# PEER gate spreading moved to token-paired F16 one-hot tiles on the Vector engine, with a new pacing of expert blocks against it

A Trainium2 kernel in Tile, reviewed for correctness before it was run.

## The reference

~~~python
import math
import jax, jax.numpy as jnp
from jax import lax
import numpy as np
D_MODEL = 2048
BATCH = 1
SEQ = 256
DEPTH = 1
HEAD_DIM = 128
ATTN_HEADS = 8
ATTN_KV_HEADS = 2
ATTN_GROUP = ATTN_HEADS // ATTN_KV_HEADS
WINDOW = 128
ATTN_BLOCK = 128
N_BUCKETS = 32
MAX_DISTANCE = 128
DN_HEADS = 8
DN_KEY_DIM = 128
DN_VAL_DIM = 128
CONV_WIDTH = 5
DN_CHUNK = 64
MIX_WIDTH = ATTN_HEADS * HEAD_DIM + DN_HEADS * DN_VAL_DIM
PEER_HEADS = 8
PEER_NKEYS = 128
PEER_EXPERTS = PEER_NKEYS * PEER_NKEYS
PEER_QDIM = 256
PEER_HALF = PEER_QDIM // 2
PEER_TOPK = 16
PEER_BLOCK = 128
DEEPNORM_ALPHA = (2.0 * DEPTH) ** 0.25
DEEPNORM_BETA = (8.0 * DEPTH) ** -0.25
LN_EPS = 1e-5
RMS_EPS = 1e-6
SPLIT_SIZES = (ATTN_HEADS * HEAD_DIM, ATTN_KV_HEADS * HEAD_DIM, ATTN_KV_HEADS * HEAD_DIM,
               DN_HEADS * DN_KEY_DIM, DN_HEADS * DN_KEY_DIM, DN_HEADS * DN_VAL_DIM, DN_HEADS * DN_VAL_DIM,
               2 * DN_HEADS, 2 * DN_HEADS)
IN_WIDTH = int(sum(SPLIT_SIZES))
SPLIT_POINTS = tuple(int(c) for c in np.cumsum(SPLIT_SIZES)[:-1])
CONV_CH = 2 * DN_HEADS * DN_KEY_DIM + DN_HEADS * DN_VAL_DIM
kernel_name = "hymba_swa_gdn_peer_deepnorm"
def _layer_norm(x, g, b):
    xf = x.astype(jnp.float32)
    mu = jnp.mean(xf, axis=-1, keepdims=True)
    var = jnp.mean(jnp.square(xf - mu), axis=-1, keepdims=True)
    return ((xf - mu) * lax.rsqrt(var + LN_EPS) * g.astype(jnp.float32) + b.astype(jnp.float32)).astype(x.dtype)
def _l2norm(t):
    return t * lax.rsqrt(jnp.sum(t * t, axis=-1, keepdims=True) + RMS_EPS)
def _t5_bucket(rel):
    nb = N_BUCKETS // 2
    max_exact = nb // 2
    ret = jnp.where(rel > 0, nb, 0)
    n = jnp.abs(rel)
    large = max_exact + (jnp.log(jnp.maximum(n, 1).astype(jnp.float32) / max_exact)
                         / math.log(MAX_DISTANCE / max_exact) * (nb - max_exact)).astype(jnp.int32)
    large = jnp.minimum(large, nb - 1)
    return ret + jnp.where(n < max_exact, n, large)
def _window_attention(q, k, v, sink, rel_bias):
    B, S = q.shape[0], q.shape[1]
    nb = S // ATTN_BLOCK
    qb = q.reshape(B, nb, ATTN_BLOCK, ATTN_KV_HEADS, ATTN_GROUP, HEAD_DIM)
    def band(t):
        tp = jnp.pad(t, ((0, 0), (ATTN_BLOCK, ATTN_BLOCK), (0, 0), (0, 0)))
        parts = [tp[:, o * ATTN_BLOCK: o * ATTN_BLOCK + S].reshape(B, nb, ATTN_BLOCK, ATTN_KV_HEADS, HEAD_DIM)
                 for o in range(3)]
        return jnp.concatenate(parts, axis=2)
    kb, vb = band(k), band(v)
    rel = jnp.arange(3 * ATTN_BLOCK)[None, :] - jnp.arange(ATTN_BLOCK)[:, None] - ATTN_BLOCK
    bias = rel_bias[_t5_bucket(rel)]
    bias = jnp.transpose(bias, (2, 0, 1)).reshape(ATTN_KV_HEADS, ATTN_GROUP, ATTN_BLOCK, 3 * ATTN_BLOCK)
    kpos = (jnp.arange(nb)[:, None] - 1) * ATTN_BLOCK + jnp.arange(3 * ATTN_BLOCK)[None, :]
    mask = (jnp.abs(rel) <= WINDOW)[None] & ((kpos >= 0) & (kpos < S))[:, None, :]
    s = (jnp.einsum('bnqhgd,bnkhd->bnhgqk', qb, kb).astype(jnp.float32) * (HEAD_DIM ** -0.5)
         + bias.astype(jnp.float32))
    s = jnp.where(mask[None, :, None, None], s, -jnp.inf)
    sk = sink.astype(jnp.float32).reshape(1, 1, ATTN_KV_HEADS, ATTN_GROUP, 1, 1)
    m = jnp.maximum(jnp.max(s, axis=-1, keepdims=True), sk)
    p = jnp.exp(s - m)
    den = jnp.sum(p, axis=-1, keepdims=True) + jnp.exp(sk - m)
    o = jnp.einsum('bnhgqk,bnkhd->bnqhgd', (p / den).astype(v.dtype), vb)
    return o.reshape(B, S, ATTN_HEADS * HEAD_DIM)
def _short_conv(x, w):
    pad = CONV_WIDTH // 2
    y = lax.conv_general_dilated(x, w[:, None, :].astype(x.dtype), window_strides=(1,),
                                 padding=((pad, pad),), dimension_numbers=('NWC', 'WIO', 'NWC'),
                                 feature_group_count=x.shape[-1])
    return jax.nn.silu(y)
def _chunk_gated_delta(q, k, v, g, beta):
    B, H, S, Dk = q.shape
    Dv = v.shape[-1]
    C = DN_CHUNK
    N = S // C
    chunks = lambda t: t.reshape((B, H, N, C) + t.shape[3:])
    q = chunks(q * (Dk ** -0.5))
    k = chunks(k)
    v = chunks(v)
    beta = chunks(beta)
    g = jnp.cumsum(chunks(g), axis=-1)
    incl = jnp.tril(jnp.ones((C, C), bool))
    strict = jnp.tril(jnp.ones((C, C), bool), -1)
    diff = g[..., :, None] - g[..., None, :]
    decay = jnp.where(incl, jnp.exp(jnp.where(incl, diff, 0.0)), 0.0)
    kb = k * beta[..., None]
    L = jnp.where(strict, jnp.einsum('bhnid,bhnjd->bhnij', kb, k) * decay, 0.0)
    eye = jnp.eye(C, dtype=L.dtype)
    T = lax.linalg.triangular_solve(L + eye, jnp.broadcast_to(eye, L.shape), left_side=True,
                                    lower=True, unit_diagonal=True)
    u = T @ (v * beta[..., None])
    w = T @ (kb * jnp.exp(g)[..., None])
    A = jnp.einsum('bhnid,bhnjd->bhnij', q, k) * decay
    qg = q * jnp.exp(g)[..., None]
    kd = k * jnp.exp(g[..., -1:] - g)[..., None]
    gl = jnp.exp(g[..., -1])
    def step(state, inp):
        qg_i, kd_i, u_i, w_i, A_i, gl_i = inp
        v_new = u_i - w_i @ state
        o = qg_i @ state + A_i @ v_new
        state = state * gl_i[..., None, None] + jnp.einsum('bhck,bhcv->bhkv', kd_i, v_new)
        return state, o
    xs = tuple(jnp.moveaxis(t, 2, 0) for t in (qg, kd, u, w, A, gl))
    _, o = lax.scan(step, jnp.zeros((B, H, Dk, Dv), q.dtype), xs)
    return jnp.moveaxis(o, 0, 2).reshape(B, H, S, Dv)
def _deltanet(dq, dk, dv, dz, dbeta, da, conv_w, a_log, dt_bias, norm_w):
    B, S = dq.shape[0], dq.shape[1]
    f32 = jnp.float32
    qkv = _short_conv(jnp.concatenate([dq, dk, dv], axis=-1), conv_w)
    q, k, v = jnp.split(qkv, [DN_HEADS * DN_KEY_DIM, 2 * DN_HEADS * DN_KEY_DIM], axis=-1)
    heads = lambda t, d: t.reshape(B, S, DN_HEADS, d).transpose(0, 2, 1, 3).astype(f32)
    q = _l2norm(heads(q, DN_KEY_DIM))
    k = _l2norm(heads(k, DN_KEY_DIM))
    v = heads(v, DN_VAL_DIM)
    beta = jax.nn.sigmoid(dbeta.astype(f32)).reshape(B, S, 2, DN_HEADS).transpose(2, 0, 3, 1)
    a = da.astype(f32).reshape(B, S, 2, DN_HEADS).transpose(2, 0, 3, 1)
    g = -jnp.exp(a_log.astype(f32))[:, None, :, None] * jax.nn.softplus(a + dt_bias.astype(f32)[:, None, :, None])
    o_fwd = _chunk_gated_delta(q, k, v, g[0], beta[0])
    flip = lambda t: jnp.flip(t, axis=2)
    o_bwd = flip(_chunk_gated_delta(flip(q), flip(k), flip(v), flip(g[1]), flip(beta[1])))
    o = (o_fwd + o_bwd).transpose(0, 2, 1, 3)
    o = o * lax.rsqrt(jnp.mean(o * o, axis=-1, keepdims=True) + RMS_EPS) * norm_w.astype(f32)
    z = dz.reshape(B, S, DN_HEADS, DN_VAL_DIM).astype(f32)
    return (o * jax.nn.silu(z)).reshape(B, S, DN_HEADS * DN_VAL_DIM).astype(dq.dtype)
def _peer(h, wq, keys, u, v):
    B, S, D = h.shape
    T = B * S
    t = h.reshape(T, D)
    q = (t @ wq).reshape(T, PEER_HEADS, 2, PEER_HALF)
    s = jnp.einsum('thpd,pkd->thpk', q, keys).astype(jnp.float32)
    sv, si = lax.top_k(s, PEER_TOPK)
    cand = (sv[:, :, 0, :, None] + sv[:, :, 1, None, :]).reshape(T, PEER_HEADS, PEER_TOPK * PEER_TOPK)
    cidx = (si[:, :, 0, :, None] * PEER_NKEYS + si[:, :, 1, None, :]).reshape(T, PEER_HEADS, PEER_TOPK * PEER_TOPK)
    top_s, top_c = lax.top_k(cand, PEER_TOPK)
    eidx = jnp.take_along_axis(cidx, top_c, axis=-1).reshape(T, PEER_HEADS * PEER_TOPK)
    gate = jax.nn.softmax(top_s, axis=-1).reshape(T, PEER_HEADS * PEER_TOPK).astype(h.dtype)
    nblk = T // PEER_BLOCK
    def block(args):
        tb, ib, gb = args
        act = jax.nn.gelu(jnp.einsum('tpd,td->tp', u[ib], tb), approximate=False)
        return jnp.einsum('tp,tpd->td', act * gb, v[ib])
    out = lax.map(block, (t.reshape(nblk, PEER_BLOCK, D),
                          eidx.reshape(nblk, PEER_BLOCK, PEER_HEADS * PEER_TOPK),
                          gate.reshape(nblk, PEER_BLOCK, PEER_HEADS * PEER_TOPK)))
    return out.reshape(B, S, D)
def _layer(x, w_in, conv_w, a_log, dt_bias, dn_norm_w, attn_sink, rel_bias, w_out,
           ln1_g, ln1_b, peer_wq, peer_keys, peer_u, peer_v, ln2_g, ln2_b):
    B, S = x.shape[0], x.shape[1]
    proj = x @ w_in
    aq, ak, av, dq, dk, dv, dz, dbeta, da = jnp.split(proj, SPLIT_POINTS, axis=-1)
    attn = _window_attention(aq.reshape(B, S, ATTN_HEADS, HEAD_DIM),
                             ak.reshape(B, S, ATTN_KV_HEADS, HEAD_DIM),
                             av.reshape(B, S, ATTN_KV_HEADS, HEAD_DIM), attn_sink, rel_bias)
    dn = _deltanet(dq, dk, dv, dz, dbeta, da, conv_w, a_log, dt_bias, dn_norm_w)
    mix = jnp.concatenate([attn, dn], axis=-1) @ w_out
    h = _layer_norm(DEEPNORM_ALPHA * x + mix, ln1_g, ln1_b)
    return _layer_norm(DEEPNORM_ALPHA * h + _peer(h, peer_wq, peer_keys, peer_u, peer_v), ln2_g, ln2_b)
def setup_inputs(seed: int = 0) -> dict:
    key = jax.random.key(seed)
    ks = jax.random.split(key, 17)
    f32 = jnp.float32
    nrm = lambda k, shape, scale: jax.random.normal(k, shape, f32) * scale
    x = nrm(ks[0], (BATCH, SEQ, D_MODEL), 1.0)
    w_in = nrm(ks[1], (DEPTH, D_MODEL, IN_WIDTH), D_MODEL ** -0.5)
    conv_w = nrm(ks[2], (DEPTH, CONV_WIDTH, CONV_CH), CONV_WIDTH ** -0.5)
    a_log = jnp.log(jax.random.uniform(ks[3], (DEPTH, 2, DN_HEADS), f32, 1.0, 16.0))
    dt = jnp.exp(jax.random.uniform(ks[4], (DEPTH, 2, DN_HEADS), f32, math.log(1e-3), math.log(1e-1)))
    dt_bias = dt + jnp.log(-jnp.expm1(-dt))
    dn_norm_w = 1.0 + nrm(ks[5], (DEPTH, DN_VAL_DIM), 0.02)
    attn_sink = nrm(ks[6], (DEPTH, ATTN_HEADS), 0.5)
    rel_bias = nrm(ks[7], (N_BUCKETS, ATTN_HEADS), 0.5)
    w_out = nrm(ks[8], (DEPTH, MIX_WIDTH, D_MODEL), MIX_WIDTH ** -0.5 * DEEPNORM_BETA)
    ln1_g = 1.0 + nrm(ks[9], (DEPTH, D_MODEL), 0.02)
    ln1_b = nrm(ks[10], (DEPTH, D_MODEL), 0.02)
    peer_wq = nrm(ks[11], (DEPTH, D_MODEL, PEER_HEADS * PEER_QDIM), D_MODEL ** -0.5)
    peer_keys = nrm(ks[12], (DEPTH, 2, PEER_NKEYS, PEER_HALF), PEER_HALF ** -0.5)
    peer_u = nrm(ks[13], (DEPTH, PEER_EXPERTS, D_MODEL), D_MODEL ** -0.5)
    peer_v = nrm(ks[14], (DEPTH, PEER_EXPERTS, D_MODEL), DEEPNORM_BETA * PEER_HEADS ** -0.5)
    ln2_g = 1.0 + nrm(ks[15], (DEPTH, D_MODEL), 0.02)
    ln2_b = nrm(ks[16], (DEPTH, D_MODEL), 0.02)
    return {"x": x, "w_in": w_in, "conv_w": conv_w, "a_log": a_log, "dt_bias": dt_bias,
            "dn_norm_w": dn_norm_w, "attn_sink": attn_sink, "rel_bias": rel_bias, "w_out": w_out,
            "ln1_g": ln1_g, "ln1_b": ln1_b, "peer_wq": peer_wq, "peer_keys": peer_keys,
            "peer_u": peer_u, "peer_v": peer_v, "ln2_g": ln2_g, "ln2_b": ln2_b}
def reference(x, w_in, conv_w, a_log, dt_bias, dn_norm_w, attn_sink, rel_bias, w_out,
              ln1_g, ln1_b, peer_wq, peer_keys, peer_u, peer_v, ln2_g, ln2_b):
    for l in range(DEPTH):
        x = _layer(x, w_in[l], conv_w[l], a_log[l], dt_bias[l], dn_norm_w[l], attn_sink[l], rel_bias,
                   w_out[l], ln1_g[l], ln1_b[l], peer_wq[l], peer_keys[l], peer_u[l], peer_v[l],
                   ln2_g[l], ln2_b[l])
    return x
_drawn_inputs = setup_inputs
def setup_inputs(seed=0):
    import zlib
    import numpy as np
    out = dict(_drawn_inputs(seed))
    spreads = {}
    factors = {'dn_norm_w': 7.108, 'attn_sink': 41.436, 'ln2_g': 7.541, 'ln2_b': 7.966, 'rel_bias': 4.424}
    for name, (base, spread) in spreads.items():
        noise = np.random.default_rng([zlib.crc32(name.encode()), seed]).standard_normal(out[name].shape)
        drawn = base * np.exp(spread * noise) if base else spread * noise
        out[name] = __import__('jax').numpy.asarray(drawn.astype(out[name].dtype))
    for name, factor in factors.items():
        out[name] = (out[name] * factor).astype(out[name].dtype)
    return out
~~~

## The kernel before

This version passed the check below.

Parts that the change does not touch are left out, as marked.

~~~python
from contextlib import ExitStack
import numpy as np
import concourse.bass as bass
from concourse import mybir
F32 = mybir.dt.float32
F32R = mybir.dt.float32r
BF16 = mybir.dt.bfloat16
F16 = mybir.dt.float16
U32 = mybir.dt.uint32
AF = mybir.ActivationFunctionType
ALU = mybir.AluOpType
AX = mybir.AxisListType
PSUM = bass.MemoryType.PSUM
DRAM = bass.MemoryType.DRAM
P = 128
T = 256
TB = 2
D = 2048
KT = 16
AH = 8
KVH = 2
DH = 8
ALPHA = 2.0 ** 0.25
LN_EPS = 1e-5
RMS_EPS = 1e-6
QK_SCALE = 128.0 ** -0.5
NEG = -1e30
GATE = 2.0 ** 14
NJ = 128
JH = 64
AHEAD = 200
ORDER = [0, 1, 4, 5, 2, 6, 7, 3]
LAST = {3: 0, 6: 4, 7: 7}
GROUP = 8
XP = [(0, 1), (1, 3), (4, 4), (8, 4), (12, 4)]
WAV = [(0, 1), (1, 3), (4, 3), (7, 3), (10, 3), (13, 3)]
WARM = 12
WARM1 = 10
UP = 2
DECAYS = {(1, 1): (2, 3), (2, 1): (3, 4), (3, 1): (4, 5), (3, 4): (5, 6), (4, 1): (6, 8)}
EXPS = {(2, 4): (2, 4), (4, 4): (4, 8)}
DEEP = 8
LATE = 4
HOLD = 4
HELD = 4
JS = [*range(JH, NJ), *range(JH)]
HF = NJ - HELD
CUTS = [[(0, 512, 0), (1024, 1536, 1), (512, 1024, 0), (1536, 2048, 1)],
        [(1664, 2048, 1), (0, 640, 0), (640, 1280, 0), (1280, 1664, 0)]]
def build(tc, a, dbg=None):
# ... lines 51 to 53 left out
    with ctx:
        base = ctx.enter_context(tc.tile_pool(name="base", bufs=1))
        stm = ctx.enter_context(tc.tile_pool(name="stm", bufs=2))
        sml = ctx.enter_context(tc.tile_pool(name="sml", bufs=2))
        psum = ctx.enter_context(tc.tile_pool(name="psum", bufs=4, space=PSUM))
        dram = ctx.enter_context(tc.tile_pool(name="dram", bufs=1, space=DRAM))
        def gps():
            t = psum.tile([P, 512], F32, tag="g", name="gps", bufs=2)
# ... lines 62 to 66 left out
        def cps():
            t = psum.tile([P, 512], F32, tag="c", name="cps", bufs=4)
            return t
        def sps():
            t = psum.tile([P, 512], F32, tag="s", name="sps", bufs=2)
# ... lines 72 to 76 left out
        def stream(src, w=512, into=None):
            n = src.shape[1]
            raw = stm.tile([P, 1024], F32, tag="raw", name="raw", bufs=3)
            nc.sync.dma_start(raw[:, :n], src)
            parts = []
            for c in range(0, n, w):
                if into:
                    hi, lo = (t[:, c // w] for t in into)
                else:
                    hi = depth[0].tile([P, 512], F32R, tag="hi", name="hi", bufs=depth[1])
                    lo = depth[0].tile([P, 512], F32R, tag="lo", name="lo", bufs=depth[1])
# ... lines 88 to 95 left out
        def stationary(src):
            for half in range(2):
                parts = stream(src[half])
                for k in range(8):
                    hi, lo = parts[k // 4]
                    c = slice(k % 4 * P, k % 4 * P + P)
                    yield half * 8 + k, hi[:, c], lo[:, c]
        def block(src, m2):
            ps = fps()
            for kt, hi, lo in stationary(src):
                big = lambda s, e: nc.tensor.matmul(ps, hi, m2[:, kt].rearrange("p a t -> p (a t)"), start=s, stop=e)
                small = lambda: nc.tensor.matmul(ps[:, :T], lo, m2[:, kt, 0], start=False, stop=False)
                if kt < KT - 1:
                    big(kt == 0, False)
# ... lines 110 to 123 left out
        def narrow(src, m2):
            gen = pieces(src, m2)
            while True:
                try:
                    next(gen)
                except StopIteration as e:
                    return e.value
        def w_out_mms(acc, parts, p, first, last, tbs=(0, 1)):
            for c, (hi, lo) in enumerate(parts):
                for tb in tbs:
                    r = slice(tb * P, tb * P + P)
                    for j, (n, w) in enumerate(((0, hi), (0, lo), (1, hi))):
                        nc.tensor.matmul(acc[tb], mix2[:, p * 2 + c, n, r], w, start=first and c + j == 0,
# ... lines 137 to 141 left out
        def gather(ps, out):
            tmp = uw.tile([P, T], F32, tag="tmp", name="tmp")
            nc.scalar.activation(tmp, ps[:, T:], AF.Copy)
            nc.vector.tensor_add(out, ps[:, :T], tmp)
        ident = base.tile([P, P], F32)
        nc.gpsimd.dma_start(ident, a["c_ident"])
        mhalf = base.tile([P, 4], F32)
        nc.vector.memset(mhalf, -0.5)
        def scales(st):
            mv = sml.tile([P, 2], F32, tag="mv", name="mv")
            nc.vector.bn_aggr(mv, st)
            ve = sml.tile([P, 1], F32, tag="ve", name="ve")
            nc.vector.tensor_scalar_add(ve, mv[:, 1:2], LN_EPS)
            rs = sml.tile([P, 1], F32, tag="rs", name="rs")
            nc.gpsimd.tensor_tensor(rs, ve, mhalf[:, :1], op=ALU.pow)
            nb = sml.tile([P, 1], F32, tag="nb", name="nb")
            nc.vector.scalar_tensor_tensor(nb, mv[:, 0:1], -1.0, rs, op0=ALU.mult, op1=ALU.mult)
            return rs, nb, mv[:, 0:1]
        mpool = ctx.enter_context(tc.tile_pool(name="mpool", bufs=1))
        x2 = mpool.tile([P, KT, 2, T], F32R, tag="m2", name="x2")
        hnat_d = dram.tile([T, D], F32)
        fd = dram.tile([AH, 511], F32)
        fw_d = dram.tile([AH, P, 512], F32)
        lsc = dram.tile([DH, 4, 4, 32, 32], F32)
        xsc = dram.tile([DH, 4, 4, 32, 32], F32)
        V = nc.vector
        G = nc.gpsimd
        with tc.tile_pool(name="mixp", bufs=1) as mixp:
            mix2 = mixp.tile([P, KT, 2, T], F32R)
            with tc.tile_pool(name="fc", bufs=1) as fc, tc.tile_pool(name="fw", bufs=2) as fw:
                def big(name):
                    t = fw.tile([P, 8, P], F32, tag="big", name=name, bufs=4)
# ... lines 174 to 181 left out
                rest = fw.tile([P, 512], BF16, tag="c2", name="rest", bufs=5)
# ... lines 183 to 186 left out
                avs = fc.tile([P, TB, KVH, P], F32)
                ba = fc.tile([P, TB, 32], F32)
# ... lines 189 to 191 left out
                for m, (k0, n) in enumerate(WAV):
# ... lines 193 to 197 left out
                    for k, (hi, lo) in enumerate(parts):
                        kt = k0 + k
                        c = slice(0, 288)
                        for tb in range(TB):
                            r = slice(tb * P, tb * P + P)
                            nc.tensor.matmul(pav[tb][:, :288], x2[:, kt, 0, r], hi[:, c], start=kt == 0, stop=False)
                            nc.tensor.matmul(pav[tb][:, :288], x2[:, kt, 0, r], lo[:, c], start=False, stop=False)
# ... lines 205 to 210 left out
                cst = fc.tile([P, 801], F32)
                nc.sync.dma_start(cst, a["consts"])
                sel = fc.tile([96, 32], BF16)
                nc.gpsimd.dma_start(sel, a["c_sel"])
                cut = np.cumsum([0, 16, 16, 2 * P, 120, 3 * P, 1, AH])
                part = [cst[:, i:j] for i, j in zip(cut[:-1], cut[1:])]
                dtb, nea, nw, sink = part[0], part[1], part[5], part[6]
                negm, lvl = (part[i].rearrange("p (n i) -> p n i", i=P) for i in (2, 4))
                tri = fw.tile([P, 2, P], F32, tag="c2", name="tri", bufs=5)
                nc.gpsimd.dma_start(tri, a["c_tri"])
                cw = part[3].rearrange("p (n i) -> p n i", i=5)
                ones = fw.tile([P, P], F32, tag="c2", name="ones", bufs=5)
                V.memset(ones, 1.0)
                relb = fc.tile([33, AH], F32)
                nc.gpsimd.dma_start(relb[:32], a["rel_bias"])
                V.memset(relb[32:33], NEG)
                def gt(name):
                    t = fc.tile([P, TB, 16], F32, name=name)
                    return t
                def gw(name):
                    t = fw.tile([P, TB, 16], F32, tag="t1", name=name, bufs=8)
                    return t
                b16 = lambda t: t[:, None, :].to_broadcast([P, TB, 16])
                beta = gt("beta")
                nc.scalar.activation(beta, ba[:, :, 0:16], AF.Exp, scale=-1.0)
# ... lines 236 to 258 left out
                at = fc.tile([P, DH, 4, P], F32)
                lm = fc.tile([P, DH, 4, P], F32)
                kqs = fc.tile([P, DH, TB, 2, P], F32)
                rvs = fc.tile([P, DH, TB, P], F32)
                brks = fc.tile([P, DH, TB, 2], F32)
                ris = fc.tile([P, DH, 2, TB], F32)
                rqs = fc.tile([P, DH, TB], F32)
                pads = []
                for i in range(2):
                    t = fc.tile([P, T + 4], F32, name=f"pad{i}")
# ... lines 269 to 271 left out
                def decay(h):
                    pd = cps()
                    for m in range(4):
                        r = h * 4 + m
                        nc.tensor.matmul(pd[:, m * P:m * P + P], sel[:, r:r + 1].to_broadcast([96, P]), grow,
                                         start=True, stop=True)
                    for tb in range(TB):
                        for d in range(2):
                            m = tb * 2 + d
                            col = gc[:, tb, d * 8 + h:d * 8 + h + 1]
                            V.scalar_tensor_tensor(at[:, h, m], pd[:, m * P:m * P + P], col, negm[:, d],
                                                   op0=ALU.subtract, op1=ALU.add)
                            if d:
                                V.scalar_tensor_tensor(lm[:, h, m], pd[:, m * P:m * P + P], col, negm[:, 0],
                                                       op0=ALU.subtract, op1=ALU.subtract)
                def decay_exp(h0, h1):
                    nc.scalar.activation(at[:, h0:h1], at[:, h0:h1], AF.Exp)
                    for h in range(h0, h1):
                        nc.scalar.activation(lm[:, h, 1::2], lm[:, h, 1::2], AF.Exp, scale=-1.0)
                split = lambda x: x.rearrange("p (b t) -> p b t", b=TB)
                m4 = lambda t: t.rearrange("p (b d) i -> p b d i", b=TB)
                def conv(i, h, out):
                    pad = pads[(h * 3 + i) % 2]
                    nc.scalar.activation(pad[:, 2:T + 2], narrow(a["wT"][10 + i * 8 + h], x2), AF.Copy)
                    ch = i * 8 + h
                    cv = fw.tile([P, T], F32, tag="t1", name="cv", bufs=8)
# ... lines 298 to 302 left out
                def prepare(h):
                    kq = kqs[:, h]
                    vt = fw.tile([P, TB, P], F32, tag="t1", name="vt", bufs=8)
# ... lines 306 to 311 left out
                    ss = fw.tile([P, 2, TB], F32, tag="ss", name="ss")
# ... lines 313 to 328 left out
                    rk = fw.tile([P, TB], F32, tag="rk", name="rk")
# ... lines 330 to 332 left out
                    brk = brks[:, h]
                    G.tensor_tensor(brk, beta[:, :, h::8], ri[:, 0, :, None].to_broadcast([P, TB, 2]), op=ALU.mult)
                    nbrk = fw.tile([P, TB, 2], F32, tag="nbrk", name="nbrk")
                    V.tensor_scalar_mul(nbrk, brk, -1.0)
# ... lines 337 to 343 left out
                    for tb in range(TB):
                        for d in range(2):
                            m = tb * 2 + d
                            V.scalar_tensor_tensor(lm[:, h, m], gr[:, tb, 0], nbrk[:, tb, d:d + 1],
                                                   lm[:, h, m] if d else at[:, h, m], op0=ALU.mult, op1=ALU.mult)
                    V.tensor_mul(m4(at[:, h]), gr[:, :, 1:2].to_broadcast([P, TB, 2, P]), m4(at[:, h]))
                    if h in LAST:
                        h0 = LAST[h]
                        for b in range(4):
                            r = slice(b * 32, b * 32 + 32)
                            nc.sync.dma_start(lsc[h0:h + 1, :, b].rearrange("h m r c -> r (h m) c"),
                                              lm[r, h0:h + 1, :, r].rearrange("r h m c -> r (h m) c"))
                def substitute(h0):
                    hs = slice(h0, h0 + GROUP)
                    n = GROUP * 16
                    rows = lambda t: t[:n].rearrange("p m i -> p (m i)")
                    lp = rows(big("lp")).rearrange("p (r c) -> p r c", c=32)
                    nc.sync.dma_start(lp, lsc[hs].rearrange("h m b r c -> (h m b) r c"))
# ... lines 362 to 367 left out
                    for i in range(1, 32):
                        tv = tm[:, :i * i].rearrange("p (c m) -> p c m", m=i)
                        V.tensor_mul(tv, xp[:, :i, :i].rearrange("p m c -> p c m"),
                                     lp[:, None, :i, i].to_broadcast([n, i, i]))
                        V.tensor_reduce(xp[:, i, :i], tv, axis=AX.X, op=ALU.add)
                        yield
                    nc.sync.dma_start(xsc[hs].rearrange("h m b r c -> (h m b) (r c)"), xf_)
                    for b in range(4):
                        r = slice(b * 32, b * 32 + 32)
                        nc.sync.dma_start(lm[r, hs, :, r].rearrange("r h m c -> r (h m) c"),
                                          xsc[hs, :, b].rearrange("h m r c -> r (h m) c"))
                    yield
                def chain(h):
                    kq, rv, brk = kqs[:, h], rvs[:, h], brks[:, h]
                    lt = lm[:, h]
                    flat = lambda t: t.rearrange("p m i -> p (m i)")
                    quad = lambda t: t.rearrange("p (m i) -> p m i", m=4)
                    def flip(x):
                        pt = cps()
# ... lines 387 to 389 left out
                    def off(x, li):
# ... lines 391 to 393 left out
                        pm = fw.tile([P, 4, P], F32, tag="c2", name="pm", bufs=5)
                        V.tensor_mul(pm, quad(pp), lvl[:, li:li + 1].to_broadcast([P, 4, P]))
                        return pm
                    x0 = big("x0")
                    G.tensor_tensor(x0[:, :4], lt, lvl[:, 2:3].to_broadcast([P, 4, P]), op=ALU.mult)
                    yield
                    pm = off(x0, 0)
                    flip(x0)
                    kd = fw.tile([P, 2, P], F32, tag="t1", name="kd", bufs=8)
                    rb = fw.tile([P, TB, P], F32, tag="t1", name="rb", bufs=8)
                    nb = fw.tile([P, 1], F32, tag="nb", name="nb")
# ... lines 405 to 431 left out
                    vn = fw.tile([P, 4, P], F32, tag="c2", name="vn", bufs=5)
# ... lines 433 to 441 left out
                    st = fw.tile([P, 2, P], F32, tag="t1", name="st", bufs=8)
# ... lines 443 to 449 left out
                    ob = fw.tile([P, TB, P], F32, tag="t1", name="ob", bufs=8)
# ... lines 451 to 453 left out
                    for tb in range(TB):
                        d = 1 - tb
                        nc.scalar.activation(ob[:, tb], pkq[:, tb, 1], AF.Copy,
                                             scale=eg[:, tb, d * 8 + h:d * 8 + h + 1])
                    yield
# ... lines 459 to 464 left out
                    s3 = fw.tile([P, TB], F32, tag="s3", name="s3")
                    for tb in range(TB):
                        po = cps()
                        for d in (tb, 1 - tb):
                            m = tb * 2 + d
                            nc.tensor.matmul(po[:, :P], at[:, h, m], vn[:, m], start=d == tb, stop=d != tb)
                        V.tensor_add(ob[:, tb], po[:, :P], ob[:, tb])
                        nc.scalar.activation(po[:, P:2 * P], ob[:, tb], AF.Square, accum_out=s3[:, tb:tb + 1])
                    yield
                    G.tensor_tensor(s3, s3, ris[:, h, 1], op=ALU.mult)
# ... lines 475 to 477 left out
                    for tb in range(TB):
                        nc.scalar.activation(rv[:, tb], ob[:, tb], AF.Copy, scale=s3[:, tb:tb + 1])
                    yield
                    yield
                    finish(h)
                    yield
                def gate_block(h):
                    zt = fw.tile([P, T], F32, tag="zt", name="zt")
# ... lines 486 to 488 left out
                def finish(h):
                    zt = fw.tile([P, T], F32, tag="zt", name="zt")
# ... lines 491 to 497 left out
                ka = fc.tile([P, KVH, T], F32)
                def key_block(kv):
                    nc.scalar.activation(ka[:, kv], narrow(a["wT"][8 + kv], x2), AF.Copy)
                def bias_table():
                    oneh = big("oneh").rearrange("p m i -> p (m i)")[:33, :511]
                    nc.gpsimd.dma_start(oneh, a["c_bucket"])
                    pf = cps()
                    nc.tensor.matmul(pf[:AH, :511], relb, oneh, start=True, stop=True)
                    fsb = big("fsb").rearrange("p m i -> p (m i)")[:AH, :511]
                    V.tensor_copy(fsb, pf[:AH, :511])
                    nc.gpsimd.dma_start(fd, fsb)
                    nc.gpsimd.dma_start(fw_d[:, :, :511], bass.AP(tensor=fd.tensor, offset=fd.offset,
                                                                  ap=[[511, AH], [0, P], [1, 511]]))
                def query_block(h):
                    qa = fw.tile([P, T], F32, tag="qa", name="qa")
# ... lines 513 to 516 left out
                def attend(h, qa):
                    bias = fw.tile([P, 384], F32, tag="bias", name="bias")
                    nc.gpsimd.dma_start(bias, bass.AP(tensor=fw_d.tensor, offset=fw_d.offset + h * P * 512 + 127,
                                                      ap=[[511, P], [1, 384]]))
                    kv = h // 4
# ... lines 522 to 525 left out
                    sc = fw.tile([P, TB, T], F32, tag="sc", name="sc")
# ... lines 527 to 530 left out
                    mx = fw.tile([P, TB], F32, tag="mx", name="mx")
                    V.reduce_max(mx, sc, axis=AX.X)
                    V.tensor_scalar(mx, mx, sink[:, h:h + 1], -1.0, op0=ALU.max, op1=ALU.mult)
                    den = fw.tile([P, TB], F32, tag="den", name="den")
# ... lines 535 to 537 left out
                    es = fw.tile([P, TB], F32, tag="es", name="es")
# ... lines 539 to 549 left out
                    pt = fw.tile([P, 2, T], F32, tag="pt", name="pt", bufs=1)
# ... lines 551 to 558 left out
                def pump(gen, n):
                    for _ in range(n):
                        next(gen, None)
                turn[0] = True
                preps = [prepare(h) for h in range(DH)]
                next(preps[0])
                pg = cps()
                pgc = pg[:, :32].rearrange("p (t h) -> p t h", t=TB)
                pgl = pg[:, 32:64].rearrange("p (t h) -> p t h", t=TB)
                for tb in range(TB):
                    for d in range(2):
# ... lines 570 to 574 left out
                gr3 = fw.tile([P, 3, DH, 4], BF16, tag="c2", name="gr3", bufs=5)
                identb = fw.tile([P, P], BF16, tag="c2", name="identb", bufs=5)
                G.tensor_copy(identb, ident)
                gm = gc.rearrange("p b (d h) -> p h b d", d=2)
                gq = fw.tile([P, TB, 16], F32, tag="c2", name="gq", bufs=5)
# ... lines 580 to 586 left out
                grow = fc.tile([96, P], BF16)
# ... lines 588 to 599 left out
                for h in range(DH + 1):
                    for n, i in enumerate((h, h, h - 1, h - 1, h)):
                        if 0 <= i < DH and (h or n):
                            next(preps[i], None)
                        if (h, n) in DECAYS:
                            for hh in range(*DECAYS[h, n]):
# ... lines 606 to 624 left out
                def attention():
                    qa = yield from query_block(0)
                    for h in range(AH):
                        gen = attend(h, qa)
                        next(gen)
                        yield
                        if h + 1 < AH:
# ... lines 632 to 647 left out
            with tc.tile_pool(name="lnp", bufs=1) as lnp:
                hx = lnp.tile([P, TB, D], F32)
                nc.gpsimd.dma_start(hx, a["x"].rearrange("(b p) d -> p b d", p=P))
                gb1 = lnp.tile([P, 2, KT], F32)
                nc.gpsimd.dma_start(gb1, a["ln1_gb"])
                hl = [lnp.tile([P, KT, 512], F32R, name=f"hl{n}") for n in range(2)]
                accs += [[cps(), cps()], [cps(), cps()], [sps(), sps()]]
                st = [lnp.tile([P, 4, 6], F32, name=f"st{tb}") for tb in range(TB)]
                h2 = mpool.tile([P, KT, 2, T], F32R, tag="m2", name="h2")
                def drain(tb, q):
                    c = slice(q * 512, q * 512 + 512)
                    V.scalar_tensor_tensor(hx[:, tb, c], hx[:, tb, c], ALPHA, accs[q][tb], op0=ALU.mult, op1=ALU.add)
                    V.bn_stats(st[tb][:, q], hx[:, tb, c])
# ... lines 661 to 665 left out
                def norm1(tb):
# ... lines 667 to 672 left out
                    for q in range(4):
# ... lines 674 to 679 left out
                        ht = lnp.tile([P, 4, P], F32, tag="ht", name="ht", bufs=2)
                        for k in range(4):
                            kt = q * 4 + k
                            V.tensor_scalar(ht[:, k], pv4[:, k], gb1[:, 0, kt:kt + 1], gb1[:, 1, kt:kt + 1],
                                            op0=ALU.mult, op1=ALU.add)
                        o = lambda s: h2[:, q * 4:q * 4 + 4, s, tb * P:tb * P + P]
                        nc.scalar.activation(o(0), ht, AF.Copy)
                        V.tensor_sub(o(1), ht, o(0).bitcast(F32))
                    nc.gpsimd.dma_start(hnat_d[tb * P:tb * P + P], hx[:, tb])
                for _ in w_out_quarter(1, accs[1]):
                    pass
                drains(0)
                held = {}
                for n, _ in enumerate(w_out_quarter(2, accs[2])):
                    if n >= 8 - HOLD:
                        held[ORDER[len(held)]] = hold(ORDER[len(held)])
                drains(1)
                for tb in range(TB):
                    for n, p in enumerate(ORDER):
                        if p not in held:
                            held[p] = hold(p)
                        w_out_mms(accs[3], held[p], p, n == 0, n == 7, (tb,))
                    if tb == 0:
                        drains(2)
                    drain(tb, 3)
                    norm1(tb)
        show("hnat", hnat_d)
        up = ctx.enter_context(tc.tile_pool(name="up", bufs=1))
        slots = [up.tile([P, JH, T], F32, name="slots0")]
        slot = lambda j: slots[j // JH][:, j % JH]
        iota = up.tile([P, P], F16)
        nc.gpsimd.dma_start(iota, a["c_iota"])
        it = up.tile([P, T], F16)
        jt = up.tile([P, T], F16)
        gp = up.tile([P, T, 2], F16)
        iota16 = iota[:, None, :16].to_broadcast([P, 16, 16])
        rctx = ExitStack()
        deep = rctx.enter_context(tc.tile_pool(name="deep", bufs=1))
        uw = rctx.enter_context(tc.tile_pool(name="uwr", bufs=2))
        rt = rctx.enter_context(tc.tile_pool(name="rt", bufs=2))
        keys = rt.tile([P, 2, P], F32, tag="keys", name="keys", bufs=1)
        nc.gpsimd.dma_start(keys, a["keysT"])
        rout = [[rt.tile([P, 8, 16], F32, tag=f"r{n}{tb}", name="rout", bufs=1) for n in "ijg"] for tb in range(TB)]
        scs = {}
        def q_block(h, part):
            qt = rt.tile([P, T], F32, tag="qt", name="qt", bufs=3)
            gather(block(a["wq"][h * 2 + part], h2), qt)
            return h, part, qt
        def score(h, part, qt):
            if part == 0:
                scs[h] = [cps(), None]
            pss = scs[h][0]
            for tb in range(TB):
                nc.tensor.matmul(pss[:, (tb * 2 + part) * P:(tb * 2 + part + 1) * P], qt[:, tb * P:tb * P + P],
                                 keys[:, part], start=True, stop=True)
            if part == 1:
                sc = rt.tile([P, TB, 2, P], F32, tag="sc", name="sc", bufs=8)
                nc.scalar.activation(sc.rearrange("p a b c -> p (a b c)"), pss, AF.Copy)
                scs[h][1] = sc
# ... lines 739 to 744 left out
        def route(h):
            sc = scs[h][1]
            for tb in range(TB):
                sv = rt.tile([P, 2, 16], F32, tag="sv", name="sv")
                si = rt.tile([P, 2, 16], U32, tag="si", name="si")
                w = rt.tile([P, 256], F32, tag="w", name="w")
# ... lines 751 to 753 left out
                cd = rt.tile([P, 16, 16], F32, tag="cd", name="cd")
                V.tensor_add(cd, sv[:, 0, :, None].to_broadcast([P, 16, 16]),
                             sv[:, 1, None, :].to_broadcast([P, 16, 16]))
                ti = rt.tile([P, 3, 16], U32, tag="ti", name="ti")
                top16(cd.rearrange("p a b -> p (a b)"), rout[tb][2][:, h], ti[:, 0], w)
                V.tensor_single_scalar(ti[:, 1], ti[:, 0], 4, op=ALU.logical_shift_right)
                V.tensor_single_scalar(ti[:, 2], ti[:, 0], 15, op=ALU.bitwise_and)
                ab = rt.tile([P, 2, 16], F16, tag="ab", name="ab")
                V.tensor_copy(ab, ti[:, 1:3])
                sf = rt.tile([P, 2, 16], F16, tag="sf", name="sf")
                V.tensor_copy(sf, si)
                yield
                oh = rt.tile([P, 2, 16, 16], F16, tag="oh", name="oh")
                for part in range(2):
                    V.tensor_tensor(oh[:, part], ab[:, part, :, None].to_broadcast([P, 16, 16]), iota16,
                                    op=ALU.is_equal)
                    V.tensor_tensor(oh[:, part], oh[:, part], sf[:, part, None, :].to_broadcast([P, 16, 16]),
                                    op=ALU.mult)
                    V.tensor_reduce(rout[tb][part][:, h], oh[:, part], axis=AX.X, op=ALU.add)
                yield
        def gates(tb):
            gv = rout[tb][2]
            b8 = lambda x: x.to_broadcast([P, 8, 16])
            top = rt.tile([P, 8, 1], F32, tag="top", name="top")
            V.tensor_copy(top, gv[:, :, 0:1])
            V.tensor_tensor(gv, gv, b8(top), op=ALU.subtract)
            nc.scalar.activation(gv, gv, AF.Exp)
            sm = rt.tile([P, 8], F32, tag="sm", name="sm")
            V.tensor_reduce(sm, gv, axis=AX.X, op=ALU.add)
            V.reciprocal(sm, sm)
            V.tensor_tensor(gv, gv, b8(sm[:, :, None]), op=ALU.mult)
            show(f"ri{tb}", rout[tb][0])
            show(f"rj{tb}", rout[tb][1])
            show(f"rg{tb}", gv)
            pr = cps()
            for n in range(3):
                nc.tensor.transpose(pr[:, n * P:n * P + P], rout[tb][n].rearrange("p h s -> p (h s)"), ident)
            r = slice(tb * P, tb * P + P)
            V.tensor_copy(it[:, r], pr[:, 0:P])
            V.tensor_copy(jt[:, r], pr[:, P:2 * P])
            pg = pr[:, 2 * P:3 * P]
            V.tensor_scalar_mul(gp[:, r, 0], pg, GATE)
            V.scalar_tensor_tensor(gp[:, r, 1], pg, GATE, gp[:, r, 0], op0=ALU.mult, op1=ALU.subtract)
        def spread(stage):
            j0 = JH if stage else 0
            for t0 in range(0, T, 8):
                pgm = cps()
                for u0 in range(t0, t0 + 8, 4):
                    ts = slice(u0, u0 + 4)
                    oa = uw.tile([P, 4, P], F16, tag="oa", name="oa")
                    V.tensor_tensor(oa, iota[:, None, :].to_broadcast([P, 4, P]),
                                    it[:, ts, None].to_broadcast([P, 4, P]), op=ALU.is_equal)
                    ob = uw.tile([P, 4, JH], F16, tag="obb", name="obb")
                    V.tensor_tensor(ob, iota[:, None, j0:j0 + JH].to_broadcast([P, 4, JH]),
                                    jt[:, ts, None].to_broadcast([P, 4, JH]), op=ALU.is_equal)
                    gb = uw.tile([P, 4, 2, JH], F16, tag="gb", name="gb")
                    for n in range(2):
                        nc.gpsimd.tensor_tensor(gb[:, :, n], ob, gp[:, ts, n:n + 1].to_broadcast([P, 4, JH]),
                                                op=ALU.mult)
                    for t in range(4):
                        o = (u0 - t0 + t) * JH
                        for n in range(2):
                            nc.tensor.matmul(pgm[:, o:o + JH], oa[:, t], gb[:, t, n], start=n == 0, stop=n == 1)
                dst = slots[stage][:, :, t0:t0 + 8].rearrange("p j t -> p t j")
                pvw = pgm.rearrange("p (t j) -> p t j", t=8)
                if stage:
                    V.tensor_scalar_mul(dst, pvw, 1 / GATE)
                else:
                    V.scalar_tensor_tensor(dst, pvw, 1 / GATE, dst, op0=ALU.mult, op1=ALU.mult)
                yield
        def u_block(j):
            ps = block(a["u"][j], h2)
            act = uw.tile([P, T], F32, tag="act", name="act")
            gather(ps, act)
            if j < JH:
                nc.scalar.activation(slot(j), act, AF.Gelu)
            else:
                nc.scalar.activation(act, act, AF.Gelu)
                nc.gpsimd.tensor_tensor(slot(j), slot(j), act, op=ALU.mult)
        def blocks():
            last = None
            for h in range(8):
                for part in range(2):
                    q = q_block(h, part)
                    if last:
                        score(*last)
                    last = q
                    yield
            for j in range(NJ):
                u_block(j)
                if j == 0:
                    score(*last)
                done[0] = j + 1
                yield
        done = [0]
        turn[:] = True, 0
        share[0] = 256
        work = blocks()
        next(work), next(work), next(work)
        depth[:] = deep, DEEP
        for h in range(8):
            for n, _ in enumerate(route(h)):
                if n != 3:
                    next(work)
        for tb in range(TB):
            gates(tb)
            next(work)
        rctx.close()
        depth[:] = stm, 4
        vw = ctx.enter_context(tc.tile_pool(name="vw", bufs=2))
        sctx = ExitStack()
        sp2 = sctx.enter_context(tc.tile_pool(name="sp2", bufs=1))
        uctx = ExitStack()
        uw = uctx.enter_context(tc.tile_pool(name="uw", bufs=2))
        slots.append(sp2.tile([P, JH, T], F32, name="slots1"))
        share[0] = 0
        for _ in spread(1):
            next(work)
        while done[0] < JH:
            next(work)
        for _ in spread(0):
            next(work, None)
        for _ in work:
            pass
        show("slots0", slots[0])
        show("slots1", slots[1])
        uctx.close()
        tail = mpool.tile([P, 4, D], F32, tag="m2", name="tail")
        share[0] = 0
        acc = [[gps(), gps(), sps(), sps()], [cps() for _ in range(4)]]
        st = [vw.tile([P, 4, 6], F32, name=f"st{tb}", bufs=1) for tb in range(TB)]
        def weights(j, wh, wl):
            nc.scalar.activation(wh, slot(j), AF.Copy)
            nc.vector.tensor_sub(wl, slot(j), wh.bitcast(F32))
            return wh, wl
        def v_mms(j, n, tb, w, m, last=False):
            r = slice(tb * P, tb * P + P)
            for i, (x, y) in enumerate(((0, 0), (0, 1), (1, 0))):
                nc.tensor.matmul(acc[tb][n], w[x][:, r], m[y], start=j == JS[0] and i == 0,
                                 stop=last and i == 2)
        def held_part(j, half):
            n = JS.index(j) - HF
            return stream(a["v"][j, half], into=[hv[:, n, half * 2:half * 2 + 2, k] for k in range(2)])
        def load_tail():
            for _ in range(8):
                yield
            for k in range(2):
                for n in range(2):
                    nc.sync.dma_start(tail[:, n], hnat_d[n * P:n * P + P]) if k == 0 else None
                    yield
                for n in range(2, 4):
                    nc.sync.dma_start(tail[:, n], row(a["ln2" if k else "ln1"][n - 2]))
                    yield
                if k == 0:
                    for n, op in ((2, ALU.mult), (3, ALU.add)):
                        for c in range(0, D, 1024):
                            nc.gpsimd.tensor_tensor(tail[:, 0:2, c:c + 1024], tail[:, 0:2, c:c + 1024],
                                                    tail[:, n:n + 1, c:c + 1024].to_broadcast([P, TB, 1024]), op=op)
                    for _ in range(16):
                        yield
# ... lines 914 to 916 left out
        for nj, j in enumerate(JS[:HF]):
            if nj == JH:
                sctx.close()
                hp = ctx.enter_context(tc.tile_pool(name="hp", bufs=1))
                hv = hp.tile([P, HELD, 4, 2, 512], F32R)
                ht = hp.tile([P, HELD, 2, T], F32R)
            w = weights(j, vw.tile([P, T], F32R, tag="wh", name="wh"), vw.tile([P, T], F32R, tag="wl", name="wl"))
            parts = stream(a["v"][j, 0]) + stream(a["v"][j, 1])
            for n in range(4):
                for tb in range(TB):
                    v_mms(j, n, tb, w, parts[n])
            next(tails, None)
            back = HF - 1 - nj
            if back % 3 == 0 and back // 3 < 2 * HELD:
# ... lines 931 to 935 left out
        def finish_columns(tb, c0, c1, rs, nb, pool):
            y = tail[:, tb, c0:c1]
            g, b = tail[:, 2, c0:c1], tail[:, 3, c0:c1]
            if pool:
                nc.scalar.activation(y, y, AF.Identity, scale=rs, bias=nb[0])
                nc.gpsimd.tensor_tensor(y, y, g, op=ALU.mult)
                nc.gpsimd.tensor_tensor(y, y, b, op=ALU.add)
            else:
                V.scalar_tensor_tensor(y, y, nb[1], g, op0=ALU.subtract, op1=ALU.mult)
                V.scalar_tensor_tensor(y, y, rs, b, op0=ALU.mult, op1=ALU.add)
            (nc.scalar if tb and pool else nc.sync).dma_start(a["out"][tb * P:tb * P + P, c0:c1], y)
# ... lines 947 to 956 left out
def _masks():
    i = np.arange(P)
    r, c = i[:, None], i[None, :]
    f = np.float32
    tri = np.stack([r <= c, r >= c], 1).astype(f)
# ... lines 962 to 979 left out
def layout(inputs):
# ... lines 981 to 984 left out
    tri, neg, lvl = _masks()
    row = lambda t: np.broadcast_to(t.reshape(1, -1), (P, t.size))
    consts = [row(i["dt_bias"]), row(i["a_log"]), neg,
              i["conv_w"][0].reshape(5, 24, P).transpose(2, 1, 0), lvl, i["dn_norm_w"], row(i["attn_sink"])]
    r = {
# ... lines 990 to 1007 left out
        "c_sel": np.tile(np.eye(32, dtype=np.float32), (3, 1)).astype(ml_dtypes.bfloat16),
        "c_iota": np.tile(np.arange(P, dtype=np.float32), (P, 1)).astype(np.float16),
    }
    return {k: np.ascontiguousarray(v) for k, v in r.items()}
def kernel(**inputs):
# ... lines 1013 to 1017 left out
    a = {k: nc.dram_tensor(k, v.shape, mybir.dt.from_np(v.dtype), kind="ExternalInput").ap()
         for k, v in arrays.items()}
    a["out"] = nc.dram_tensor("out", (T, D), F32, kind="ExternalOutput").ap()
# ... lines 1021 to 1025 left out
~~~

## The change

The change rebuilds `spread` so that the one-hot tiles `oa`, `ob` and the gated tile `gb` hold two tokens side by side in the innermost dimension. Every F16 operand of the Vector instructions then has a dense pair at unit step, so they can run in the faster 16-bit mode. The gate multiply moves from GpSimd to the Vector engine, eight tokens are handled per instruction instead of four, and the PSUM drain writes `slots` in its own order. The driver loops also issue two expert blocks per spread step, so that TensorE has more work while the Vector engine builds the gates.

~~~diff
--- before.py
+++ after.py
@@ -710,9 +710,11 @@
         iota = up.tile([P, P], F16)
         nc.gpsimd.dma_start(iota, a["c_iota"])
         it = up.tile([P, T], F16)
         jt = up.tile([P, T], F16)
-        gp = up.tile([P, T, 2], F16)
+        gp = up.tile([P, 2, T], F16)
+        twin = up.tile([P, P, 2], F16)
+        V.tensor_copy(twin, iota[:, :, None].to_broadcast([P, P, 2]))
         iota16 = iota[:, None, :16].to_broadcast([P, 16, 16])
         rctx = ExitStack()
         deep = rctx.enter_context(tc.tile_pool(name="deep", bufs=1))
         uw = rctx.enter_context(tc.tile_pool(name="uwr", bufs=2))
@@ -791,32 +793,30 @@
             r = slice(tb * P, tb * P + P)
             V.tensor_copy(it[:, r], pr[:, 0:P])
             V.tensor_copy(jt[:, r], pr[:, P:2 * P])
             pg = pr[:, 2 * P:3 * P]
-            V.tensor_scalar_mul(gp[:, r, 0], pg, GATE)
-            V.scalar_tensor_tensor(gp[:, r, 1], pg, GATE, gp[:, r, 0], op0=ALU.mult, op1=ALU.subtract)
+            V.tensor_scalar_mul(gp[:, 0, r], pg, GATE)
+            V.scalar_tensor_tensor(gp[:, 1, r], pg, GATE, gp[:, 0, r], op0=ALU.mult, op1=ALU.subtract)
         def spread(stage):
             j0 = JH if stage else 0
             for t0 in range(0, T, 8):
                 pgm = cps()
-                for u0 in range(t0, t0 + 8, 4):
-                    ts = slice(u0, u0 + 4)
-                    oa = uw.tile([P, 4, P], F16, tag="oa", name="oa")
-                    V.tensor_tensor(oa, iota[:, None, :].to_broadcast([P, 4, P]),
-                                    it[:, ts, None].to_broadcast([P, 4, P]), op=ALU.is_equal)
-                    ob = uw.tile([P, 4, JH], F16, tag="obb", name="obb")
-                    V.tensor_tensor(ob, iota[:, None, j0:j0 + JH].to_broadcast([P, 4, JH]),
-                                    jt[:, ts, None].to_broadcast([P, 4, JH]), op=ALU.is_equal)
-                    gb = uw.tile([P, 4, 2, JH], F16, tag="gb", name="gb")
+                pair = lambda x, n: x.rearrange("p (g u) -> p g u", u=2)[:, :, None, :].to_broadcast([P, 4, n, 2])
+                ts = slice(t0, t0 + 8)
+                oa = uw.tile([P, 4, P, 2], F16, tag="oa", name="oa", bufs=1)
+                V.tensor_tensor(oa, twin[:, None].to_broadcast([P, 4, P, 2]), pair(it[:, ts], P), op=ALU.is_equal)
+                ob = uw.tile([P, 4, JH, 2], F16, tag="obb", name="obb")
+                V.tensor_tensor(ob, twin[:, None, j0:j0 + JH].to_broadcast([P, 4, JH, 2]), pair(jt[:, ts], JH),
+                                op=ALU.is_equal)
+                gb = uw.tile([P, 2, 4, JH, 2], F16, tag="gb", name="gb")
+                for n in range(2):
+                    V.tensor_tensor(gb[:, n], ob, pair(gp[:, n, ts], JH), op=ALU.mult)
+                for t in range(8):
                     for n in range(2):
-                        nc.gpsimd.tensor_tensor(gb[:, :, n], ob, gp[:, ts, n:n + 1].to_broadcast([P, 4, JH]),
-                                                op=ALU.mult)
-                    for t in range(4):
-                        o = (u0 - t0 + t) * JH
-                        for n in range(2):
-                            nc.tensor.matmul(pgm[:, o:o + JH], oa[:, t], gb[:, t, n], start=n == 0, stop=n == 1)
-                dst = slots[stage][:, :, t0:t0 + 8].rearrange("p j t -> p t j")
-                pvw = pgm.rearrange("p (t j) -> p t j", t=8)
+                        nc.tensor.matmul(pgm[:, t * JH:t * JH + JH], oa[:, t // 2, :, t % 2],
+                                         gb[:, n, t // 2, :, t % 2], start=n == 0, stop=n == 1)
+                dst = slots[stage][:, :, t0:t0 + 8]
+                pvw = pgm.rearrange("p (t j) -> p j t", t=8)
                 if stage:
                     V.tensor_scalar_mul(dst, pvw, 1 / GATE)
                 else:
                     V.scalar_tensor_tensor(dst, pvw, 1 / GATE, dst, op0=ALU.mult, op1=ALU.mult)
@@ -868,11 +868,14 @@
         slots.append(sp2.tile([P, JH, T], F32, name="slots1"))
         share[0] = 0
         for _ in spread(1):
             next(work)
+            if done[0] < JH:
+                next(work)
         while done[0] < JH:
             next(work)
         for _ in spread(0):
+            next(work, None)
             next(work, None)
         for _ in work:
             pass
         show("slots0", slots[0])
~~~

## The check

The check is the build for the chip, then a run in the instruction-level simulator with its race detector on. The run must end, and the outputs must be finite and agree with the reference within bounds. The ways it can end:

A. it passes
B. a data race: two accesses to the same memory (SBUF, PSUM or DRAM) that nothing orders, a PSUM bank conflict among them
C. a semaphore race: a wait that different increments can meet, or an increment or clear that is not ordered with a wait and can change what the wait sees
D. deadlock or hang: instructions wait on each other for ever, whether the build finds the cycle, the simulator stops, or the run times out
E. NaN or inf turns up in an output or on the way
F. wrong values: finite, but they differ from the reference by more than the check allows
G. a read of memory that was never written or still holds another tile's data, or an access out of bounds
H. the build refuses the kernel: no space, an operand or instruction that the hardware rules do not allow, or a check of the builder such as low-precision accumulation
I. the chip stops the program with an error

## The review, before the run

**Pacing of `work` against `spread(1)` (least trusted).** `u_block(j)` for `j >= JH` runs `nc.gpsimd.tensor_tensor(slot(j), slot(j), act, op=ALU.mult)`. It reads all 256 tokens of one row of `slots[1]`. The only writer of that row beforehand is `spread(1)`, eight tokens per trip, through `dst = slots[stage][:, :, t0:t0 + 8]`. So `u_block(64)` must be traced after the 32nd trip. Tile orders accesses by the order they are traced, so it cannot repair a read placed before its writer.

Count the steps of `work` before the spread:
- Three come from `next(work), next(work), next(work)`.
- `route(h)` visibly yields twice per `tb`, so at least four times. With `if n != 3` that is at least 3 × 8 = 24.
- Two come from the `gates` loop.

That is at least 29 steps. Sixteen are query blocks, so `done[0]` is at least 13. Hidden lines in `route` could only raise it. The old loop took one step per trip and passed, so the start value is at most 33.

The new loop takes an unconditional `next(work)` and a second under `if done[0] < JH`. From 13, `done[0]` is 63 after trip 25. On trip 26 the first step makes it 64 and the guard skips the second. On trip 27 the first, unguarded step runs `u_block(64)`. Only tokens 0..215 of `slots[1]` are written then; 216..255 are not. A start of 29 would reach the same point on trip 19. Safety needs a start of at most 3, which the count rules out.

`slots1` comes from `sp2`, opened after `rctx.close()`. By the visible sizes its first row lies over the former `deep` tiles, so the unwritten bytes hold old weight pieces. The simulator should refuse the read. Were it allowed, later trips would overwrite those tokens with the bare gate and lose the activation factor, giving wrong values.

**Pacing of `spread(0)`.** The `while done[0] < JH` loop precedes it, so all of `slots[0]` has its Gelu values. `next(work, None)` tolerates exhaustion. Safe.

**SBUF space.** `oa` stays 2 KiB (`bufs=1`). `obb` grows from 1 to 2 KiB, `gb` from 2 to 4 KiB, and `twin` adds 512 B. Summing visible pools in this phase (base 544, stm 28672, sml 256, mpool 32768, up 68352, vw 4288, sp2 65536, uw 12288) gives 212704 bytes per partition. The Trainium skill's SBUF page puts usable space near 208 KiB, 212992 bytes. That is tight, but the mixing phase of the passing version sums to almost as much. The later `hp` phase is about 208600.

**Layouts.** `pair(it[:, ts], P)` is [P,4,1,2] broadcast to [P,4,128,2]; token `t` sits at `[t // 2, :, t % 2]`, which the matmul indexes. `twin[:, None, j0:j0 + JH]` keeps the column offset. `gp[:, n, ts]` matches the new [P,2,T] writes in `gates`. The operands need three free dimensions, as existing Vector operands do. Step-2 F16 matmul operands lie within their tiles.

**PSUM.** `pgm` is one bank of 8 × 64 columns. Each column range opens and closes its own two-matmul group before the next, as before. The drain `"p (t j) -> p j t"` matches the [P,64,8] order of `dst`, and each Vector instruction has only one PSUM input.

**Slots and semaphores.** With `oa` single-buffered, the next write waits for this trip's matmuls, which depend on nothing later. No cycle is visible, and Tile generates the waits; nothing is hand-synchronised.

**Numerics.** Indices up to 127 are exact in F16, and the gate times 2^14 is at most 16384. The high and low split is unchanged.

Chances: A 2, B 1, C 1, D 1, E 5, F 8, G 78, H 3, I 1.

Forecast: G.

## The result

The version read memory that it had not written, or went out of bounds.

~~~text
RuntimeError: Attempt to read data for sbuf tensor slots1_9597 (id: 1571) accessed memory that's potentially conflicting with
  - hi_9554 (line 86, 
~~~

## The repair

A later version passed the same check. Against the failing version:

~~~diff
--- before.py
+++ after.py
@@ -862,21 +862,21 @@
         depth[:] = stm, 4
         vw = ctx.enter_context(tc.tile_pool(name="vw", bufs=2))
         sctx = ExitStack()
         sp2 = sctx.enter_context(tc.tile_pool(name="sp2", bufs=1))
         uctx = ExitStack()
         uw = uctx.enter_context(tc.tile_pool(name="uw", bufs=2))
         slots.append(sp2.tile([P, JH, T], F32, name="slots1"))
         share[0] = 0
         for _ in spread(1):
-            next(work)
-            if done[0] < JH:
-                next(work)
+            for _ in range(2):
+                if done[0] < JH:
+                    next(work)
         while done[0] < JH:
             next(work)
         for _ in spread(0):
             next(work, None)
             next(work, None)
         for _ in work:
             pass
         show("slots0", slots[0])
         show("slots1", slots[1])
~~~

## Why

**The fault.** The fault is in the driver loop around `spread(1)`, not in the new tile layout:

`for _ in spread(1):`
`next(work)`
`if done[0] < JH:`
`next(work)`

Only the second step is guarded. Each trip of `spread(1)` writes eight tokens of every row of `slots[1]`, through `dst = slots[stage][:, :, t0:t0 + 8]`. `u_block(j)` with `j >= JH` runs `nc.gpsimd.tensor_tensor(slot(j), slot(j), act, op=ALU.mult)`, which reads all 256 tokens of one row. `u_block(64)` must therefore be traced no earlier than the body of trip 32.

**The count.**
- The visible lines take at least 3 + 24 + 2 = 29 steps of `work` before the spread. Sixteen of them are query blocks, so `done[0]` starts at 13 or more.
- The old loop took one unguarded step per trip. It reached at most `start + 32` by the last trip, which is safe for any start up to 33.
- The new loop takes two steps per trip until `done[0]` reaches 64. From 13 it stands at 63 after trip 25. On trip 26 the first step makes it 64 and the guard skips the second.
- On trip 27 the unguarded step runs `u_block(64)`. By then 27 × 8 = 216 tokens are written, so tokens 216 to 255 are not.
- One block then follows per trip. Blocks 64 to 68 read incomplete rows, and block 69 falls on trip 32 and is complete.
- The doubled loop is safe only for a start of 3 or less.

**The message.** `slots1` is allocated in `sp2`, which is opened after `rctx.close()` has released `deep`. From `depth[:] = deep, DEEP` until that close, the `hi` tiles came from `deep`. The read therefore reaches bytes that `slots1` owns but has not written and that earlier belonged to a `hi` tile, which fits the part of the tool's text that is shown.

**The repair.** The repair puts both steps under `if done[0] < JH:` inside `for _ in range(2):`. Nothing in this loop can now take `done[0]` past 64, whatever the start. `u_block(64)` is first traced in the `spread(0)` loop, after all 32 trips have written all 256 tokens. This cures the order and does not merely quiet the checker. The doubled pace is kept up to block 63; after that this loop issues no more blocks.

The `while done[0] < JH` loop and the two `next(work, None)` lines around `spread(0)` are unchanged. So are `twin`, `pair`, the [P, 2, T] form of `gp`, the single-buffered `oa` and the move of the gate multiply to VectorE. All of these are in the version that passed, so none of them caused the failure.

**Not settled.** The tool text is cut off and does not name the reading instruction; the `u_block` multiply is inferred from the code and the repair. The exact trip depends on how many times `route` yields in lines left out. A start of 13 is a lower bound, and a larger start only moves the early read to an earlier trip. That the named `hi` tile came from `deep` follows from the pool order, not from the message.

## On a chip

Yes, by the code (not run on a chip): `u_block(64)` would multiply stale bytes for the missing tokens, and later trips of `spread(1)` would then overwrite those tokens with the bare gate. The activation factor would be lost there and the output would be wrong, with no error to mark it. Semaphores would not help, because they keep the order in which the code traced the accesses.

## The review in hindsight

The review was right in both letter and place. The deciding step was to treat `work` and `spread(1)` as two counters: a floor for `done[0]` from the visible steps, then two steps per trip up to 64. That exposed "the first, unguarded step" as the one that runs `u_block(64)`.

It also drew a ceiling of 33 from the old loop having passed, and a safe start of at most 3 for the new one. The lines left out of `route` therefore could not change the verdict. It foresaw that the unwritten bytes lie over former `deep` tiles, which agrees with the `hi` tile in the message. No real flaw bears on the result.

## What to carry to other kernels

When two generators are stepped against each other, one filling a buffer in slices across a dimension and the other reading whole rows, count both to the step where the first full read occurs. Any change of pace needs that count again: the old one-step loop had no guard either and passed only because its start value was low enough. Put the guard on every step that can reach the reader before the fill is complete, not just on the added one. Automatic dependency tracking keeps the order in which accesses are traced, so it does not move a read behind a write that is traced later.
